# A change to a kernel

A Trainium2 kernel in raw Bass for eight cores. Each change is traced through the code before it is run; then its result is given, and at the end why.

## The inputs

From the reference program:

~~~python
D_MODEL = 2048
BATCH = 8
SEQ = 2048
DEPTH = 1
D_ATT = D_MODEL // 2
ATT_HEAD_DIM = 128
N_ATT_HEADS = D_ATT // ATT_HEAD_DIM
Q_BLOCK = 128
D_SSD = D_MODEL
SSD_HEAD_DIM = 64
N_SSD_HEADS = D_SSD // SSD_HEAD_DIM
SSD_GROUPS = 8
D_STATE = 128
CONV_K = 4
CHUNK = 128
D_XBC = D_SSD + 2 * SSD_GROUPS * D_STATE
D_MIX = D_ATT + D_SSD
PROJ_SIZES = (D_ATT, D_ATT, D_ATT, N_ATT_HEADS, D_ATT, D_SSD, D_XBC, N_SSD_HEADS)
D_PROJ = sum(PROJ_SIZES)
NORM_EPS = 1e-5
kernel_name = "fox_ssd_parallel_heads_deepnorm"
def setup_inputs(seed: int = 0) -> dict:
    key = jax.random.key(seed)
    ks = jax.random.split(key, 12)
    beta = (8.0 * DEPTH) ** -0.25
    x = jax.random.normal(ks[0], (BATCH, SEQ, D_MODEL), jnp.float32)
    w_in = jax.random.normal(ks[1], (DEPTH, D_MODEL, D_PROJ), jnp.float32) * D_MODEL ** -0.5
    b_forget = 2.0 + 0.5 * jax.random.normal(ks[2], (DEPTH, N_ATT_HEADS), jnp.float32)
    conv_w = jax.random.normal(ks[3], (DEPTH, CONV_K, D_XBC), jnp.float32) * CONV_K ** -0.5
    conv_b = 0.02 * jax.random.normal(ks[4], (DEPTH, D_XBC), jnp.float32)
    dt0 = jnp.exp(jax.random.uniform(ks[5], (DEPTH, N_SSD_HEADS), jnp.float32,
                                     math.log(1e-3), math.log(1e-1)))
    dt_bias = dt0 + jnp.log(-jnp.expm1(-dt0))
    a_log = jnp.log(jax.random.uniform(ks[6], (DEPTH, N_SSD_HEADS), jnp.float32, 1.0, 16.0))
    d_skip = 1.0 + 0.1 * jax.random.normal(ks[7], (DEPTH, N_SSD_HEADS), jnp.float32)
    ssd_norm_w = 1.0 + 0.1 * jax.random.normal(ks[8], (DEPTH, D_SSD), jnp.float32)
    w_out = jax.random.normal(ks[9], (DEPTH, D_MIX, D_MODEL), jnp.float32) * (D_MIX ** -0.5) * beta
    ln_g = 1.0 + 0.1 * jax.random.normal(ks[10], (DEPTH, D_MODEL), jnp.float32)
    ln_b = 0.02 * jax.random.normal(ks[11], (DEPTH, D_MODEL), jnp.float32)
    return {"x": x, "w_in": w_in, "b_forget": b_forget, "conv_w": conv_w, "conv_b": conv_b,
            "dt_bias": dt_bias, "a_log": a_log, "d_skip": d_skip, "ssd_norm_w": ssd_norm_w,
            "w_out": w_out, "ln_g": ln_g, "ln_b": ln_b}
~~~

## The kernel

This version passes the check below. Parts that the changes do not touch are left out, as marked.

~~~python
import math
import numpy as np
import concourse.bass as bass
import concourse.mybir as mybir
from concourse.bass_utils import run_bass_kernel_spmd
F32 = mybir.dt.float32
BF16 = mybir.dt.bfloat16
AF = mybir.ActivationFunctionType
ALU = mybir.AluOpType
L = 2048
D = 2048
NCORES = 8
SCALE = 1.0 / math.sqrt(128.0)
ALPHA = 2.0 ** 0.25
EPS = 1e-5
Q0, K0, V0, F0, ZA0, ZS0, XBC0, DT0 = 0, 1024, 2048, 3072, 3080, 4104, 6152, 10248
FM = ("xs0", "xs1", "B", "C", "k", "q")
def fm_cols(kind, i):
    return {"xs0": XBC0 + i * 256, "xs1": XBC0 + i * 256 + 128, "B": XBC0 + 2048 + i * 128,
            "C": XBC0 + 3072 + i * 128, "k": K0 + i * 128, "q": Q0 + i * 128}[kind]
def wpack_plan():
    offs = {}
    o = 0
    offs["fdt"] = o
    o += 16 * 64
    for i in range(8):
        for kind in FM:
            offs[(kind, i)] = o
            o += 2048
        for j in range(4):
            offs[("tok%d" % j, i)] = o
            o += 2048
    return offs, o
def make_wpack(w_in):
    offs, tot = wpack_plan()
    wp = np.zeros((128, tot), np.float32)
    w3 = w_in.reshape(16, 128, w_in.shape[1])
    blk = np.zeros((16, 128, 64), np.float32)
    blk[:, :, 0:8] = w3[:, :, F0:F0 + 8]
    blk[:, :, 32:64] = w3[:, :, DT0:DT0 + 32]
    wp[:, 0:1024] = blk.transpose(1, 0, 2).reshape(128, 1024)
    for i in range(8):
        for kind in FM:
            c = fm_cols(kind, i)
            o = offs[(kind, i)]
            wp[:, o:o + 2048] = w3[:, :, c:c + 128].transpose(1, 0, 2).reshape(128, 2048)
        t = np.concatenate([w3[:, :, V0 + i * 128:V0 + (i + 1) * 128], w3[:, :, ZA0 + i * 128:ZA0 + (i + 1) * 128],
                            w3[:, :, ZS0 + i * 256:ZS0 + (i + 1) * 256]], axis=2)
        for j in range(4):
            o = offs[("tok%d" % j, i)]
            wp[:, o:o + 2048] = t[4 * j:4 * j + 4].transpose(1, 0, 2).reshape(128, 2048)
    return wp
CP_FIELDS = [("prm", 8), ("dskip", 32), ("convw", 128), ("convb", 32), ("ident", 128), ("e127", 128),
             ("rst", 512), ("normw", 2048), ("lng", 2048), ("lnb", 2048)]
def cp_layout():
    offs = {}
    o = 0
    for n, w in CP_FIELDS:
        offs[n] = (o, w)
        o += w
    return offs, o
def make_cpack(b_forget, conv_w, conv_b, dt_bias, a_log, d_skip, ssd_norm_w, ln_g, ln_b):
    offs, tot = cp_layout()
    cp = np.zeros((128, tot), np.float32)
    def put(name, arr):
        o, w = offs[name]
        cp[:, o:o + w] = arr
    put("ident", np.eye(128, dtype=np.float32))
    e = np.zeros((128, 128), np.float32)
    e[127, :] = 1.0
    put("e127", e)
    rst = np.ones((128, 512), np.float32)
    rst[32:64, 0::128] = 0.0
    put("rst", rst)
    prm = np.zeros((128, 8), np.float32)
    prm[0:8, 0] = b_forget
    prm[32:64, 0] = dt_bias
    prm[:, 1] = 1.0
    prm[0:32, 1] = -1.0
    prm[32:64, 2] = a_log
    prm[:, 3] = -0.5
    prm[:, 4] = EPS
    put("prm", prm)
    put("dskip", np.tile(d_skip[None, :], (128, 1)))
    put("convw", conv_w.T.reshape(32, 128, 4).transpose(1, 0, 2).reshape(128, 128))
    put("convb", conv_b.reshape(32, 128).T)
    put("normw", np.tile(ssd_norm_w[None, :], (128, 1)))
    put("lng", np.tile(ln_g[None, :], (128, 1)))
    put("lnb", np.tile(ln_b[None, :], (128, 1)))
    return cp
NSLOT = 10
PROJ = (0, 1, 2)
SB, PV0, PV1, YB, CBK = 3, 4, 5, 6, 7
KORD = ("k", "xs0", "q", "xs1", "B", "C", "tok0", "tok1", "tok2", "tok3")
CONVS = ("xs0", "xs1", "B", "C")
OFF0 = (0, 0, 4, 12)
LAST = 31
def on_pe(s):
    return s < 4 or s == LAST
def unit_order():
    first = [("fdt", 0), ("k", 0), ("xs0", 0), ("q", 0), ("xs1", 0), ("tab", 0), ("k", 1), ("xs0", 1), ("q", 1),
             ("fdt", 1), ("xs1", 1), ("B", 0), ("B", 1), ("C", 0), ("tab", 1), ("C", 1)]
    first += [("tok%d" % tt, q) for q in (0, 1) for tt in range(4)]
    rest = []
    for s in range(2, 32):
        kinds = ["k", "xs0", "q", "xs1", "tok0", "B", "tok1", "C", "tok2", "tok3"]
        if s < 4:
            kinds = ["fdt"] + kinds[:4] + ["tab"] + kinds[4:]
        elif s % 4 == 0:
            kinds = ["k", "xs0", "q", "xs1", "B", "C", "tok0", "tok1", "tok2", "tok3"]
        rest += [(kind, s) for kind in kinds]
    return first + rest
UNITS = unit_order()
PLACE, UCOUNT, VORD, FORD, XORD = {}, {}, {}, {}, {}
def count_units():
    place = units = 0
    for u in UNITS:
        PLACE[u] = place
        place += 2 if u[0] == "tab" else 1
        if u[0] in ("xs0", "xs1", "B") and on_pe(u[1]):
            XORD[u] = len(XORD)
        if u[0] != "tab":
            units += 1
            UCOUNT[u] = units
        if u[0] in CONVS:
            VORD[u] = len(VORD)
        if u[0] in ("xs0", "xs1"):
            FORD[u] = len(FORD)
    for t in range(16):
        for n in range(4):
            PLACE[("out", t, n)] = place
            place += 1
count_units()
KEPT = {u: sum(w[1] % 4 < 3 for w in VORD if VORD[w] <= VORD[u]) for u in VORD}
def kept_before(v):
    return sum(w[1] % 4 < 3 for w in VORD if VORD[w] < v)
def nk(s):
    return 4 * (s % 4) + 4
ABASE = [sum(nk(x) for x in range(s)) for s in range(33)]
PRO_ACT = [(q, n) for q in range(4) for n in ("x", "e", "l", "cd", "de", "ea", "ln", "et") if q or n != "et"]
PRO_DVE = [(q, n) for q in range(4) for n in ("ab", "sp", "lg", "cy", "cs", "tk", "G", "gr", "df", "dt", "mx", "nb", "bo", "eb")
           if not (n == "cy" and q == 0) and not (n == "gr" and q == 3) and not (n in ("bo", "eb") and q == 0)]
PA = {k: n + 1 for n, k in enumerate(PRO_ACT)}
PD = {k: n + 1 for n, k in enumerate(PRO_DVE)}
def chunk(n):
    s = n // 4
    return s, s // 4, n % 16, n % 4
def states(n):
    return n + 1 - (n + 1) // 16
def offs(n):
    return n + 1 - (n // 16 + 1)
def slot_table():
    queue = list(range(10)) + [0, 1, 2, 3, 4, 5, 6, 10, 11, 12, 7, 8, 9]
    while len(queue) < 83:
        queue.append(queue[-13])
    before, held = {}, {}
    for n, k in enumerate(queue):
        before[n] = held.get(k)
        held[k] = n
    nth = [sum(q == queue[n] for q in queue[:n + 1]) for n in range(83)]
    return queue, before, nth
QUEUE, BEFORE, NTH = slot_table()
def tr_bank(x):
    return YB if x % 2 == 0 else CBK
def tr_ahead(n, bank):
    s = n // 4
    if n % 4 or s == 1 or not on_pe(s):
        return []
    steps = (0, 1) if s == 0 else (s,)
    return [u for u in XORD if u[1] in steps and tr_bank(XORD[u]) == bank]
def block_done(n):
    i, kind = n // 10, KORD[n % 10]
    return UCOUNT[("tok3" if kind[:3] == "tok" else kind, 4 * i + 3)]
def free_bank(place_of):
    kind = place_of[0]
    if kind == "out":
        return (("res", 4 * place_of[1] + place_of[2] + 1),)
    s = place_of[1]
    if kind == "fdt":
        return (("pro_act", PA[(s, "x")]),)
    if kind == "k":
        return (("kT", s + 1),)
    if kind == "q":
        return (("qT", s + 1),)
    if kind in CONVS:
        return (("acc", VORD[place_of] + 1),)
    t = 4 * s + int(kind[3:]) + 1
    return (("tz", t), ("gz", t))
FREE = {}
def count_banks():
    for u, place in PLACE.items():
        if u[0] == "tab":
            FREE[place] = (("pro_dve", PD[(u[1], "tk")]),)
            FREE[place + 1] = (("pro_act", PA[(u[1], "cd")]), ("pro_dve", PD[(u[1], "df")]))
        else:
            FREE[place] = free_bank(u)
count_banks()
UNIT = 3.46
STEP = 41.0
TILE = 20.8
GROUPS0 = [(0, 4), (4, 8), (8, 12), (12, 14)] + [(j, j + 1) for j in range(14, 24)]
GROUPS = [(4 * j, 4 * j + 4) for j in range(6)]
STREAM = [(0, 1), "k", (0, 2), (0, 3), "xs0", "q", "xs1", (1, 0), (1, 1), (1, 2), (1, 3), "B", "C",
          "tok0", "tok1", "tok2", "tok3", (2, 0), (2, 1), (2, 2), (2, 3)]
def mm(n):
    return n * 0.000421 + 0.0015
def act(n, scalars=0, total=False):
    return 0.19 + 0.095 * scalars + n * 0.000833 + (0.19 if total else 0.0)
def dve(n, scalars=0, mode=1):
    return (n / mode + 148) / 960.0 + 0.05 * scalars
def pool(n, two=True):
    return (0.6 if n == 1 else 0.2 if two else 0.35) + n * (0.0021 if two else 0.0011)
class Agenda:
    NOTICE = {"pe": 1.12, "act": 0.17, "dve": 0.17, "pool": 0.17, "sp": 0.22}
    def __init__(self):
        self.pieces = {}
    def add(self, eng, rank, length, piece, after=(), move=None):
        assert piece not in self.pieces, piece
        self.pieces[piece] = (eng, rank, length, [p for p in after if p is not None], move)
    def order(self):
        index = {p: n for n, p in enumerate(self.pieces)}
        left, then = {}, {p: [] for p in self.pieces}
        for p, (eng, rank, length, after, move) in self.pieces.items():
            left[p] = len(after)
            for x in after:
                then[x].append(p)
        ready = {p: 0.0 for p in self.pieces}
        open_ = {e: [] for e in self.NOTICE}
        free = {e: 0.0 for e in self.NOTICE}
        wire = {"pool": 0.0, "sp": 0.0}
        lists = {e: [] for e in self.NOTICE}
        for p in self.pieces:
            if not left[p]:
                open_[self.pieces[p][0]].append(p)
        while any(open_.values()):
            best = None
            for e, waiting in open_.items():
                if waiting:
                    t = max(free[e], min(ready[p] for p in waiting))
                    if best is None or t < best[0]:
                        best = (t, e)
            t, e = best
            can = [p for p in open_[e] if ready[p] <= t]
            p = min(can, key=lambda x: (self.pieces[x][1], index[x]))
            open_[e].remove(p)
            eng, rank, length, after, move = self.pieces[p]
            free[e] = end = t + length
            if move is not None:
                size, rate, late = move
                begin = max(end, wire[e])
                us = size / (rate * 1000.0)
                if e == "sp" and wire["pool"] > begin:
                    us += min(3.0 * us + 3.0, wire["pool"] - begin)
                wire[e] = begin + us
                end = begin + us + 1.6 + late
            elif e == "pe":
                end += 0.2 if p[0] not in ("unit", "out") or p[-1] in (3, 24) else 0.0
            else:
                end += 0.1 if e == "act" else 0.06
            lists[e].append(p)
            for x in then[p]:
                other = self.pieces[x][0]
                ready[x] = max(ready[x], end + (0.0 if e == other == "pe" else self.NOTICE[other]))
                left[x] -= 1
                if not left[x]:
                    open_[other].append(x)
        assert sum(len(v) for v in lists.values()) == len(self.pieces), "pieces come before themselves"
        return lists
def bank_readers(u):
    kind, s = u[0], u[-1]
    if kind == "tab":
        return [[("tab1", s)], [("cd", s), ("tab2", s)]]
    if kind == "fdt":
        return [[("px", s)]]
    if kind in ("k", "q"):
        return [[(kind, s)]]
    if kind in CONVS:
        return [[("conva", kind, s)]]
    if kind == "out":
        return [[("res", u[1], u[2])]]
    return [[("tokZ", kind, s), ("tokD", kind, s)]]
READERS = {}
for unit_, place_ in PLACE.items():
    for n_, pieces_ in enumerate(bank_readers(unit_)):
        READERS[place_ + n_] = pieces_
def plan():
    g = Agenda()
    add = g.add
    begun, rank_of = {}, {}
    t = 0.0
    for u in UNITS:
        rank_of[u] = t
        if u[0] != "tab":
            t += UNIT
        if u[0] == "tok3":
            if u[1] >= 2:
                t += 4.5
            begun[u[1] + 1] = t
    base = t
    begun[1] = begun[2]
    begun[0] = begun[2] - 4 * UNIT
    def x_piece(q, j):
        if (q, j) == (0, 0):
            return [("start", "act"), ("start", "dve")]
        return [("x3", j)] if q == 3 else [("first", STREAM.index((q, j)))]
    def block_piece(n):
        return ("first", STREAM.index(KORD[n])) if n < 10 else ("slab", n)
    def last_unit(n):
        k = KORD[n % 10]
        return ("unit", "tok3" if k[:3] == "tok" else k, 4 * (n // 10) + 3, 3)
    def tok_ready(kinds, s):
        return [("trc" if on_pe(s) else "tr", kind, s) for kind in kinds]
    def tables(q):
        return [("tab4", q)] + ([("et", q)] if q else [("ln", q)])
    def row_ready(s):
        return ("row", s % 4) if s < 8 else ("copy", s % 4)
    def att_end(s):
        return [("pv", s, nk(s) - 1)] if s >= 0 else []
# ... lines 319 to 344 left out
        prior = None
# ... lines 346 to 513 left out
        before = [last_unit(BEFORE[n])] if BEFORE[n] is not None else tables(3) + [("row", 3)]
        if i > 1 and k < 3:
            before.append(("tokD", ("tok3", "tok0", "tok3")[k], (4 * i - 3, 4 * i - 2, 4 * i - 2)[k]))
        add("pool", rank, 1.0, ("slab", n), before, (1 << 20, 300.0 if i > 1 else 230.0, 0.0))
    for n in range(10):
        add("pool", begun[14 + n] + 8, 1.0, ("wob", n), [("st_att", 9 + n)] + ([("wob", n - 2)] if n >= 2 else []),
            (1 << 20, 200.0, 0.0))
    for kb in range(24):
        if kb < 3:
            add("pool", begun[27] + 10 * kb, 1.0, ("wo", kb), [last_unit(BEFORE[80 + kb])], (1 << 20, 300.0, 0.0))
        elif kb < 14:
            m = kb - 2
            add("pool", begun[28 + m // 4] + m % 4, 1.0, ("wo", kb), [("unit", "tok3", 28 + m // 4, 3)], (1 << 20, 300.0, 0.0))
        else:
            add("sp", base - 60 + kb - 14, 0.5, ("wo", kb), [last_unit(70 + kb - 14), ("wob", kb - 14)], (1 << 19, 300.0, 0.0))
    late = [("st_att", 30), ("st_att", 31), ("st_y", 126), ("st_y", 127)]
    def mix(t):
        before = [("st_att", 28 + t // 4), ("st_y", 112 + t)]
        if t == 0:
            before += [("unit", "tok3", 28, 3)]
        elif t < 3:
            before += [("fin", "C", 31), ("fin", "B", 31)]
        else:
            before += [("out", t - 3, 3) + (GROUPS if t > 3 else GROUPS0)[-1]]
        add("sp", base - 70 if t == 0 else base + t * TILE - 40, 4.0, ("mix", t), before, (786432, 120.0, 6.0))
    def x_in(t):
        before = [("out_", t - 4)] if t >= 4 else [("unit", "tok3", 31, 3)] if t < 2 else late
        add("sp", base + t * TILE - 5, 0.5, ("x", t), before, (1 << 20, 300.0, 0.0))
    for t in range(3):
        mix(t)
    for t in range(4):
        x_in(t)
    add("sp", base + 16, 1.0, ("ln",), late, (2 << 20, 300.0, 0.0))
    for t in range(16):
        b = base + t * TILE
        for n in range(4):
            prior = READERS.get(PLACE[("out", t, n)] - 3, [])
            for a, c in (GROUPS if t else GROUPS0):
                add("pe", 1e6 + b + n * 5.2 + 0.05 * a, (c - a) * mm(512), ("out", t, n, a, c),
                    [("mix", t)] + [("wo", j) for j in range(a, c)] + list(prior))
                prior = [("out", t, n, a, c)]
            last = prior[0]
            add("dve", b + n * 5.2, dve(512) + 0.69, ("res", t, n), [last, ("x", t)] + ([("stat", t - 2)] if t >= 2 else []))
        if t < 15:
            add("dve", b + 21, 0.45, ("stat", t), [("res", t, n) for n in range(4)] + ([("norm", t - 2)] if t >= 2 else []))
            add("pool", b + 21, pool(1), ("rstd", t), [("stat", t)])
            add("dve", b + 22, dve(2048, 2, 2) + dve(2048), ("norm", t), [("rstd", t), ("ln",)])
            add("pool", b + 22, pool(2048), ("bias", t), [("norm", t)])
            add("sp", b + 23, 0.5, ("out_", t), [("bias", t)], (1 << 20, 300.0, 0.0))
            if t + 4 < 16:
                x_in(t + 4)
        else:
            add("dve", b + 21, 0.3, ("laststat",), [("res", t, n) for n in range(4)])
            add("act", b + 21, 0.3, ("lastsqrt",), [("laststat",)])
            add("dve", b + 22, 5.5, ("last",), [("lastsqrt",)])
            add("sp", b + 23, 1.5, ("last_",), [("last",)])
        if t + 3 < 16:
            mix(t + 3)
        if t == 13:
            add("act", b + 22, 1.6, ("table",), [("norm", 13)])
    return g.order()
class Gate:
    def __init__(self, e, sems):
        self.e = e
        self.sems = sems
        self.passed = {}
    def wait_ge(self, name, count):
        if count > self.passed.get(name, 0):
            self.passed[name] = count
            self.e.wait_ge(self.sems[name], count)
def build_program():
    nc = bass.Bass("TRN2", target_bir_lowering=False)
    woffs, wtot = wpack_plan()
    w0tot = 1024 + 10 * 2048
    coffs, ctot = cp_layout()
    x_tok = nc.dram_tensor("x_tok", [L, D], F32, kind="ExternalInput").ap()
    xT = nc.dram_tensor("xT", [4, 4, 128, 2048], F32, kind="ExternalInput").ap()
    wpack = nc.dram_tensor("wpack", [128, w0tot], F32, kind="ExternalInput").ap()
    whalf = nc.dram_tensor("whalf", [7, 10, 2, 128, 1024], F32, kind="ExternalInput").ap()
    w_out = nc.dram_tensor("w_out", [24, 2, 128, 1024], F32, kind="ExternalInput").ap()
    cpack = nc.dram_tensor("cpack", [128, ctot], F32, kind="ExternalInput").ap()
    out = nc.dram_tensor("out", [L, D], F32, kind="ExternalOutput").ap()
    mixd = nc.dram_tensor("mixd", [L, 3072], BF16, kind="Internal").ap()
    growd = nc.dram_tensor("growd", [16, 8, L], F32, kind="Internal").ap()
    arowd = nc.dram_tensor("arowd", [16, 16, 32, 128], F32, kind="Internal").ap()
    wob = nc.dram_tensor("wob", [10, 128, D], BF16, kind="Internal").ap()
    cur = [(nc.sbuf_base + 31) // 32 * 32]
    cnt = [0]
    def place(off, shape, dtype, name):
        cnt[0] += 1
        return nc.alloc_sbuf_tensor_at("%s_%d" % (name, cnt[0]), list(shape), dtype, offset=off)
    def alloc(shape, dtype, name):
        nb = int(np.prod(shape[1:])) * (2 if dtype == BF16 else 4)
        off = cur[0]
        cur[0] = (off + nb + 31) // 32 * 32
        assert cur[0] <= nc.sbuf_top, "SBUF overflow at %s: %d of %d" % (name, cur[0], nc.sbuf_top)
        return place(off, shape, dtype, name)
    def ring(n, shape, dtype, name):
        return [alloc(shape, dtype, name) for i in range(n)]
    xoff = cur[0]
    xq = [alloc([128, 16, 512], BF16, "xq") for _ in range(4)]
    slots = [alloc([128, 2048], BF16, "slab") for _ in range(NSLOT)]
    coff = cur[0]
    U = ring(3, [128, 515], F32, "u")
    ACC = ring(3, [128, 512], F32, "acc")
    cend = cur[0]
    cst = alloc([128, 200], F32, "cst")
    def cc(name, a=0, b=None, rows=128):
        o, w = coffs[name]
        return cst[0:rows, o + a:o + (w if b is None else b)]
    pr2 = alloc([128, 4], F32, "pr2")
    loff = cur[0]
    KT = ring(5, [128, 512], BF16, "kT")
    VV = ring(5, [128, 4, 130], BF16, "V")
    QT = ring(2, [128, 512], BF16, "qT")
    GZA = ring(2, [128, 4, 128], BF16, "gza")
    GZ = ring(2, [128, 4, 256], BF16, "gz")
    BTr = ring(2, [128, 512], BF16, "BT")
    CTr = ring(2, [128, 512], BF16, "CT")
    XSF = ring(2, [128, 512], BF16, "xsf")
    BTOK = ring(2, [128, 4, 128], BF16, "btok")
    XTOK = ring(2, [128, 4, 256], BF16, "xtok")
    TZ = ring(2, [128, 384], F32, "tz")
    HAL = [alloc([128, 4], F32, "hal") for i in range(4)]
    ROWB_OFF = cur[0]
    ROWB = ring(3, [128, 512], F32, "rowb")
    DEC = ring(2, [128, 512], BF16, "dec")
    assert cur[0] - ROWB_OFF == 8192
    CB = ring(2, [128, 128], BF16, "cb")
    XDD = ring(2, [128, 256], BF16, "xdd")
    xd = alloc([128, 256], F32, "xd")
    T1 = ring(3, [128, 256], F32, "t1")
    car = alloc([128, 256], F32, "carry")
    PRV = ring(2, [128, 256], BF16, "prev")
    SS = ring(4, [128, 2], F32, "ss")
    YN = ring(2, [128, 256], BF16, "yn")
    nw = alloc([128, 256], F32, "normw")
    GBC_OFF = cur[0]
    GBC = ring(2, [128, 512], F32, "gbc")
    TT = ring(2, [128, 512], F32, "T")
    PB = ring(3, [128, 512], BF16, "P")
    OA = ring(2, [128, 2, 130], F32, "oa")
    RI = ring(4, [128, 2], F32, "rinv")
    ATT = ring(2, [128, 4, 128], BF16, "att")
    G_tok = alloc([128, 16, 8], F32, "G_tok")
    boff = alloc([128, 24, 8], F32, "boff")
    etab = alloc([128, 16, 8], F32, "etab")
    gref = alloc([128, 4, 8], F32, "gref")
    ea = alloc([128, 16, 32], F32, "ea")
    cd = alloc([128, 16, 32], F32, "cd")
    dtde = alloc([128, 16, 32], F32, "dtde")
    nb = alloc([128, 16, 32], F32, "nb")
    st6 = alloc([128, 2, 24], F32, "st6")
    mv = alloc([128, 2, 4], F32, "mv")
    idb = alloc([128, 128], BF16, "idb")
    poff = cur[0]
    sp_, e_, cs = [alloc([64, 512], F32, "ptmp") for _ in range(3)]
    rst = alloc([64, 512], F32, "rst")
    idn = alloc([128, 256], F32, "idn")
    fdtw = alloc([128, 1024], BF16, "fdtw")
    tokt = alloc([128, 4, 128], F32, "tokt")
    tmp2 = alloc([128, 4, 32], F32, "tmp2")
    lend = cur[0]
    assert lend - poff >= 3 * 4096
    slots += [place(poff + k * 4096, [128, 2048], BF16, "slab") for k in range(3)]
    sf = place(GBC_OFF, [128, 1024], F32, "sf")
    sx = place(ROWB_OFF, [128, 2048], F32, "sx")
    wo = [slots[QUEUE[80 + n]] for n in range(3)]
    wo += [place(xoff + n * 4096, [128, 2048], BF16, "wo") for n in range(1, 12)]
    wo += [slots[QUEUE[70 + n]] for n in range(10)]
    mT = [(place(oa, [128, 16, 128], BF16, "mTa"), place(ob, [128, 8, 128], BF16, "mTb"))
          for oa, ob in ((xoff, poff + 3 * 4096), (coff, coff + 4096), (coff + 6144, coff + 6144 + 4096))]
    assert poff + 3 * 4096 + 2048 <= nc.sbuf_top and coff + 2 * 6144 <= cend
    o = (loff + 31) // 32 * 32
    xt = [place(xoff + (12 + 2 * k) * 4096, [128, D], F32, "xt") for k in range(2)]
    xt += [place(o + k * 8192, [128, D], F32, "xt") for k in range(2)]
    lng = place(o + 16384, [128, D], F32, "lng")
    lnb = place(o + 24576, [128, D], F32, "lnb")
    assert o + 32768 <= lend
    banks = [nc.alloc_psum_tensor("bank%d" % i, [128, 512], F32) for i in range(8)]
    order = plan()
    cw2 = cc("convw")
    cb2 = cc("convb")
    def conv_block(kind, i):
        return (2 * i, 2 * i + 1, 16 + i, 24 + i)[CONVS.index(kind)]
    def conv_out(kind, s):
        if kind == "B":
            return BTr[s % 2]
        if kind == "C":
            return CTr[s % 2]
        return XSF[FORD[(kind, s)] % 2]
    def tok_part(kind, s):
        if kind == "B":
            return BTOK[s % 2][:, :, :]
        return XTOK[s % 2][:, :, (0 if kind == "xs0" else 128):(128 if kind == "xs0" else 256)]
    def v4(ap2d):
        return ap2d.rearrange("p (a b) -> p a b", a=4)
    def wide(ap2d, n):
        return ap2d.unsqueeze(2).to_broadcast([128, 4, n])
    def halves(tile, src):
        return tile[:, :].rearrange("p (a w) -> p a w", a=2), src.rearrange("a p w -> p a w")
    def nth_load(s):
        return (s - 4 - s % 2) // 2 + 1
    def wait_tok(g, kinds, s):
        for kind in kinds:
            if on_pe(s):
                g.wait_ge("trc", XORD[(kind, s)] + 1)
            else:
                g.wait_ge("d_tr_%s%d" % (kind, s % 2), 16 * nth_load(s))
    def wait_tables(g, q):
        g.wait_ge("pro_act", PA[(q, "et" if q else "ln")])
        g.wait_ge("pro_dve", PD[(q, "eb" if q else "nb")])
    def wait_rows(g, i, q):
        if i < 2:
            g.wait_ge("d_row%d" % q, 32)
        else:
            g.wait_ge("d_rows%d" % q, 32)
    def wait_piece(g, q, j):
        if (q, j) == (0, 0):
            g.wait_ge("cast_act", 3)
            g.wait_ge("cast_dve", 3)
        else:
            g.wait_ge("d_xq%d_%d" % (q, j), 16)
    def wait_block(g, n):
        g.wait_ge("d_slot%d" % QUEUE[n], 16 * NTH[n])
    def wo_landed(kb):
        if kb >= 3:
            return "d_wo%d" % kb, 16
        return "d_slot%d" % QUEUE[80 + kb], 16 * NTH[80 + kb]
    def rows(i):
        return (slice(0, 1), [1, 128, 512]) if i < 2 else (slice(0, 16), [16, 8, 512])
    names = ["unit", "score", "pv", "cb", "y", "st", "trp", "tabT", "tabE", "out",
             "cast_act", "pro_act", "kT", "qT", "u", "acc", "tanh", "tz", "P", "dec", "sq", "prv", "trc", "sqrt",
             "cast_dve", "pro_dve", "fin", "gz", "T", "oam", "oaf", "att", "cbc", "mt", "car", "t1a", "t1",
             "rs1", "yn", "rinv", "res", "bn", "mean", "norm", "normed", "last", "setup",
             "halo", "hal", "mask", "sel", "xdd", "xd", "cm", "t1x", "uu", "rs2", "rstd", "bias",
             "d_cst", "d_sf", "d_sx0", "d_sx1", "d_tab", "d_nw", "d_ln"]
    names += ["tap%d" % k for k in range(3)]
    names += ["d_row%d" % q for q in range(4)] + ["d_rows%d" % q for q in range(4)]
    names += ["d_xq%d_%d" % (q, j) for q in range(4) for j in range(4) if (q, j) != (0, 0)]
    names += ["d_slot%d" % k for k in range(13)] + ["d_wo%d" % k for k in range(3, 24)]
    names += ["d_tr_%s%d" % (k, r) for k in ("xs0", "xs1", "B") for r in range(2)]
    names += ["d_rowb%d" % k for k in range(3)]
    names += ["d_%s%d" % (k, r) for k in ("gbc", "st_att", "st_y", "wob", "out") for r in range(2)]
    names += ["d_mT%d" % k for k in range(3)] + ["d_xt%d" % k for k in range(4)] + ["d_outq%d" % k for k in range(3)]
    sems = {n: nc.alloc_semaphore("s_" + n) for n in names}
    def pe_program(e):
        g = Gate(e, sems)
        def take_bank(place):
            for name, count in FREE.get(place - 3, ()):
                g.wait_ge(name, count)
            return banks[PROJ[place % 3]]
        for piece in order["pe"]:
            what = piece[0]
            if what == "unit":
                kind, s, j = piece[1:]
                i, q = s // 4, s % 4
                bk = take_bank(PLACE[(kind, s)])
                wait_piece(g, q, j)
                if kind[:3] == "tok":
                    n = 10 * i + 6 + j
                    tt = int(kind[3:])
                    wait_block(g, n)
                    sv = slots[QUEUE[n]][:, :].rearrange("p (k w) -> p k w", w=512)
                    for k in range(4):
                        ins = e.matmul(bk[:, :], xq[q][:, 4 * j + k, tt * 128:(tt + 1) * 128], sv[:, k, :],
                                       start=j == 0 and k == 0, stop=j == 3 and k == 3)
                else:
                    if kind == "fdt":
                        w, sl = 64, fdtw
                        g.wait_ge("cast_act", 1)
                        g.wait_ge("cast_dve", 1)
                    else:
                        w, n = 128, 10 * i + KORD.index(kind)
                        sl = slots[QUEUE[n]]
                        wait_block(g, n)
                    sv = sl[:, :].rearrange("p (k w) -> p k w", w=w)
                    for k in range(4):
                        ins = e.matmul(bk[0:w, :], sv[:, 4 * j + k, :], xq[q][:, 4 * j + k, :],
                                       start=j == 0 and k == 0, stop=j == 3 and k == 3)
                if j == 3:
                    ins.then_inc(sems["unit"], 1)
            elif what == "tr":
                kind, s = piece[1:]
                x = XORD[(kind, s)]
                v = banks[tr_bank(x)].bitcast(BF16)
                src = conv_out(kind, s)
                g.wait_ge("fin", VORD[(kind, s)] + 1)
                g.wait_ge("trc", x - 1)
                if s >= 2 and tr_bank(x) == YB:
                    g.wait_ge("t1", 4 * s)
                elif s >= 2:
                    g.wait_ge("cbc", 4 * s)
                    g.wait_ge("car", states(4 * s - 1))
                g.wait_ge("setup", 4)
                for c in range(4):
                    ins = e.transpose(v[:, c * 128:(c + 1) * 128], src[:, c * 128:(c + 1) * 128], idb[:, :])
                ins.then_inc(sems["trp"], 1)
            elif what == "tabT":
                q = piece[1]
                bk = take_bank(PLACE[("tab", q)])
                g.wait_ge("d_tab", 32)
                g.wait_ge("pro_dve", PD[(q, "cs")])
                for c in range(4):
                    e.transpose(bk[:, c * 128:c * 128 + 64], cs[:, c * 128:(c + 1) * 128], idn[0:64, 0:64])
                    ins = e.transpose(bk[:, c * 128 + 64:c * 128 + 128], sp_[:, c * 128:(c + 1) * 128], idn[0:64, 0:64])
                ins.then_inc(sems["tabT"], 1)
            elif what == "tabE":
                q = piece[1]
                bk = take_bank(PLACE[("tab", q)] + 1)
                g.wait_ge("pro_dve", PD[(q, "tk")])
                e.matmul(bk[:, 0:256], idn[:, 128:256], tokt[:, :, 0:64], start=True, stop=True).then_inc(sems["tabE"], 1)
            elif what == "score":
                s, kb = piece[1:]
                q, a, j = s % 4, ABASE[s] + kb, kb - 4 * (s % 4)
                c0 = max(j, 0) * 128
                if a > 0:
                    if kb > 4 * q or kb == 0:
                        g.wait_ge("T", 4 * s + max(j, 0))
                    else:
                        g.wait_ge("P", a)
                g.wait_ge("qT", s + 1)
                g.wait_ge("kT", s - q + kb // 4 + 1)
                kt = KT[(s - q + kb // 4) % 5]
                e.matmul(banks[SB][:, c0:512], kt[:, (kb % 4) * 128:(kb % 4 + 1) * 128], QT[s % 2][:, c0:512],
                         start=True, stop=True).then_inc(sems["score"], 1)
            elif what == "pv":
                s, kb = piece[1:]
                q, a, j = s % 4, ABASE[s] + kb, kb - 4 * (s % 4)
                v = VV[(s - q + kb // 4) % 5]
                p = PB[a % 3]
                if j < 0:
                    g.wait_ge("P", a + 1)
                else:
                    g.wait_ge("mask", 4 * s + j + 1)
                g.wait_ge("tz", 4 * (s - q + kb // 4) + kb % 4 + 1)
                g.wait_ge("setup", 4)
                if kb == 0:
                    g.wait_ge("oaf", 2 * s)
                if j == 0 and q > 0:
                    g.wait_ge("oam", 2 * (s - s // 4))
                for b in ((0, 1) if j < 2 else (1,)):
                    for jj in (2 * b, 2 * b + 1):
                        if jj < j:
                            continue
                        first = (kb == 0 or kb == 4 * q) and jj == 2 * b
                        final = (kb == 4 * q - 1 and jj == 2 * b + 1) or (j == 2 * b + 1 and jj == j)
                        ins = e.matmul(banks[PV0 + b][:, (jj % 2) * 130:(jj % 2) * 130 + 129],
                                       p[:, jj * 128:(jj + 1) * 128], v[:, kb % 4, 0:129], start=first, stop=final)
                ins.then_inc(sems["pv"], 1)
            elif what == "cb":
                n = piece[1]
                s, i, c, cq = chunk(n)
                ck = slice(cq * 128, (cq + 1) * 128)
                g.wait_ge("fin", VORD[("B", s)] + 1)
                g.wait_ge("fin", VORD[("C", s)] + 1)
                g.wait_ge("cbc", n)
                g.wait_ge("car", states(n - 1))
                for u in tr_ahead(n, CBK):
                    g.wait_ge("trc", XORD[u] + 1)
                e.matmul(banks[CBK][:, 0:128], BTr[s % 2][:, ck], CTr[s % 2][:, ck], start=True,
                         stop=True).then_inc(sems["cb"], 1)
            elif what == "ya" or (what == "y" and piece[1] % 16 == 0):
                n = piece[1]
                s, i, c, cq = chunk(n)
                mt, x_ = DEC[n % 2], XTOK[s % 2]
                g.wait_ge("mt", n + 1)
                wait_tok(g, ("xs0", "xs1"), s)
                g.wait_ge("t1", n)
                for u in tr_ahead(n, YB):
                    g.wait_ge("trc", XORD[u] + 1)
                for h in range(4):
                    ins = e.matmul(banks[YB][:, h * 64:(h + 1) * 64], mt[:, h * 128:(h + 1) * 128],
                                   x_[:, cq, h * 64:(h + 1) * 64], start=h == 0, stop=h == 3 and c == 0)
                if c == 0:
                    ins.then_inc(sems["y"], 1)
            elif what == "y":
                n = piece[1]
                s, i, c, cq = chunk(n)
                ck = slice(cq * 128, (cq + 1) * 128)
                g.wait_ge("prv", states(n - 1))
                e.matmul(banks[YB][:, 256:512], CTr[s % 2][:, ck], PRV[n % 2][:, :], start=False,
                         stop=True).then_inc(sems["y"], 1)
            elif what == "st":
                n = piece[1]
                s, i, c, cq = chunk(n)
                g.wait_ge("xdd", states(n))
                wait_tok(g, ("B",), s)
                g.wait_ge("cbc", n + 1)
                e.matmul(banks[CBK][:, 128:384], BTOK[s % 2][:, cq, :], XDD[n % 2][:, :], start=True,
                         stop=True).then_inc(sems["st"], 1)
            elif what == "out":
                t, n, a, b = piece[1:]
                bk = take_bank(PLACE[("out", t, n)])
                ma, mb = mT[t % 3]
                g.wait_ge("d_mT%d" % (t % 3), 32 * (t // 3 + 1))
                for j in range(a, b):
                    name, count = wo_landed(j)
                    g.wait_ge(name, count)
                    ins = e.matmul(bk[:, :], ma[:, j, :] if j < 16 else mb[:, j - 16, :],
                                   wo[j][:, n * 512:(n + 1) * 512], start=j == 0, stop=j == 23)
                if b == 24:
                    ins.then_inc(sems["out"], 1)
# ... lines 917 to 1368 left out
        def load_x(q, j):
            e.dma_start(out=xq[q][:, 4 * j:4 * j + 4, :],
                        in_=xT[q, j].rearrange("p (a b) -> p a b", b=512)).then_inc(sems["d_xq%d_%d" % (q, j)], 16)
# ... lines 1372 to 1483 left out
        def wait_late():
            g.wait_ge("att", 64)
            g.wait_ge("yn", 128)
            g.wait_ge("d_st_att0", 256)
            g.wait_ge("d_st_att1", 256)
            g.wait_ge("d_st_y0", 1024)
            g.wait_ge("d_st_y1", 1024)
# ... lines 1491 to 1640 left out
~~~

## The check

Each version is built for the chip and then run in the instruction-level simulator with its race detector on. The run must end, and the outputs must be finite and agree with the reference within bounds. A version can fail by a data race, a semaphore race, a deadlock, NaN or inf, wrong values, a read of memory that it has not written, or a refusal by the build. The simulator fills memory that was never written with NaN and refuses most reads of bytes that still belong to an earlier tile.

## Change 1, to the kernel above

~~~diff
--- before.py
+++ after.py
@@ -96,7 +96,7 @@
 OFF0 = (0, 0, 4, 12)
 LAST = 31
 def on_pe(s):
-    return s < 4 or s == LAST
+    return s < 2 or s == LAST
 def unit_order():
     first = [("fdt", 0), ("k", 0), ("xs0", 0), ("q", 0), ("xs1", 0), ("tab", 0), ("k", 1), ("xs0", 1), ("q", 1),
              ("fdt", 1), ("xs1", 1), ("B", 0), ("B", 1), ("C", 0), ("tab", 1), ("C", 1)]
~~~

### Trace

1. The single hunk changes `on_pe(s)` from `s < 4 or s == LAST` to `s < 2 or s == LAST`. At module level it touches `XORD` (hence `tr_bank`, `tr_ahead` and `trc` counts). In the plan it touches the piece names from `tok_ready`. In the programs it touches `wait_tok`, which chooses between `trc` and `d_tr_xs0/xs1/B` 0 and 1. Steps 2 and 3 move from TensorE transposes to the loading path guarded by `d_tr_*`. Buffers concerned are `XTOK`, `BTOK`, `XSF`, `BTr`, and banks `YB` and `CBK`.

2. `XORD` by hand. From `first`: xs0,0 = 0; xs1,0 = 1; xs0,1 = 2; xs1,1 = 3; B,0 = 4; B,1 = 5. Steps 2 to 30 add nothing. Step 31 gives xs0 = 6, xs1 = 7, B = 8, where there used to be 12, 13 and 14. Parities are unchanged, so step 31 keeps its banks: YB, CBK, YB.

3. Does the shortened `trc` sequence hang TensorE? In `tr`, x = 6 waits `trc` ≥ 5 and x = 8 waits ≥ 7. Nine transposes supply those if copies follow the same table. `tr_ahead(0, YB)` lists xs0,0, xs0,1 and B,0, with a largest wait of 5. `tr_ahead(8, ...)` and `tr_ahead(12, ...)` return an empty list because `on_pe` is now false. In the printed lines no `trc` count exceeds the supply.

4. Is the plan consistent? `tok_ready` returns `("tr", kind, s)` for s = 2 and 3. The additions of those pieces and the issuing code lie in omitted lines of `plan` and `sp_program`. They cannot be checked; the printed branch makes the load piece the producer.

5. What does a reader of step 2 wait for? `wait_tok` executes `g.wait_ge("d_tr_%s%d" % (kind, s % 2), 16 * nth_load(s))`, with `return (s - 4 - s % 2) // 2 + 1`. For s = 2 this is (2 - 4 - 0) // 2 + 1 = -1 + 1 = 0. For s = 3 it is (3 - 4 - 1) // 2 + 1 = 0. Both counts are therefore 0.

6. Could `Gate` still order something at count 0? Its test is `if count > self.passed.get(name, 0)`. With 0 > 0 false, no instruction is emitted. The waits of steps 2 and 3 vanish.

7. Does another wait cover the read? Chunk n = 8 has s = 2, cq = 0, and `ya` reads `x_ = XTOK[0]`. It waits `mt` ≥ 9, `t1` ≥ 8 and an empty `tr_ahead`. `mt` names the masked table in `DEC`, and `t1` 8 concerns chunks 0 to 7. Neither visibly shows that the new step 2 transposes landed in `XTOK[0]`. The earlier contents there are step 0's tokens, so a read that runs ahead takes stale, initialized data rather than NaN.

8. `st` for n = 8 reads `BTOK[0]` after `wait_tok(g, ("B",), 2)`, also empty. Its remaining waits are `xdd` ≥ `states(8)` = 9 and `cbc` ≥ 9. The first could carry an order for xs data only if its own producer waited on the load, but the shared helper gives that producer nothing; B is separate in any case. The Trainium skill's DMA page says that only the full 16 on the completion semaphore shows all data has landed. Planned order on the agenda is a timing estimate and does not replace it.

9. Middle trip: s = 4 computes nth 1 and waits 16, although step 2 would have supplied the first 16 on `d_tr_xs00`. The load of step 4 would bring 32. From s = 4 onward every wait is one load short. At s = 30, nth is 26 // 2 + 1 = 14, while loads at 2, 4, ..., 30 make 15. The reader can thus pass on the previous load's increment. This comes after step 2.

10. Does the shortfall cause a hang? Waits only became lower than their supply, so these waits do not block. No new buffer, shape or operand appears in the printed text, so space is unaffected.

11. Ranking: the first fault is at n = 8, where TensorE reads of `XTOK[0]` and `BTOK[0]` have no wait on the transfers that write them. It does not depend on timing if the detector works by ordering. The off-by-one load counts come next, and stale values would be the numerical consequence. The forecast is a data race; the unseen issuing lines leave some room for a different first report.

Verdict before the run: it fails with a data race (chance of passing: 3 in 100).

### Result

The version failed with a data race.

~~~text
RaceCondition: Single-core race (core 0)
READ(xtok_47_89) without proper synchronization with prior op WRITE(xtok_47_89) that updates s_d_tr_xs10 to 16, but this READ only waited on s_d_tr_xs10 >= 0. The prior op is SDMA packets on HWDGE queue of SP (qSPDynamicHW) engines 0,1,2,3,4,5,6,7,8,9,10,11,12,13,14,15 (#36 on engine 0).
Prior Instruction I-24259 :  SP DmaTransposeAnt out=[dt.bfloat16@xtok_47_89_set+128:[[1024, 128], [256, 4], [1, 128]]] in=[dt.bfloat16@xsf_44_86_set:[[512, 128], [1, 512]]] tile_src_rows=16 tile_src_cols=128  update:S[s_d_tr_xs10]+=16
Current Instruction I-21196 :  PL TensorTensor out=[dt.bfloat16@xdd_62_104_set:[[256, 128], [1, 256]]] in=[dt.bfloat16@xtok_47_89_set:[[1024, 128], [1, 256]], dt.float32@dtde_99_141_set+256:[[512, 128], [1, 4], [0, 64]]] op=AluOpType.mult  update:S[s_xdd]++1
~~~

## Trying a fix

Steps 5 and 6 found it: s_d_tr_xs10 >= 0 is the vanished step-2 wait for xs1, here before Pool's s_xdd product reads XTOK[0]. Step 9's short counts share the cause: nth_load still starts at step 4. It must count the loads that on_pe now leaves to SP.

~~~diff
--- before.py
+++ after.py
@@ -714,5 +714,5 @@
         return tile[:, :].rearrange("p (a w) -> p a w", a=2), src.rearrange("a p w -> p a w")
     def nth_load(s):
-        return (s - 4 - s % 2) // 2 + 1
+        return sum(not on_pe(x) and x % 2 == s % 2 for x in range(s + 1))
     def wait_tok(g, kinds, s):
         for kind in kinds:
~~~

Steps 2 and 3 now wait for 16, step 4 for 32, step 30 for 240 and step 29 for 224, matching the loads of each parity, so every shared token wait covers its own load. The shift changes nothing for TensorE steps 0, 1 and 31. The main risk is a left-out line that fixes the old boundary by a constant, for instance where XSF, BTr or a token buffer is reused; that would show as a second race or a deadlock. Chance of passing: 70 in 100.

The patched version passed the check.

The pass bears out that the new counts cure the fault, with loads on steps 2 and 3 kept; by the count, each wait asks for its own load and no later one. The lines that issue the loads, and any other callers of `nth_load`, are left out, so that the counts match them rests on the pass. Neither risk the forecast named, a race or a deadlock from a left-out line, showed; the forecast was guessing at such lines. The patch gives up no part of the change, and the printed lines show no other place to mend. The patched version was not run on a chip.

## Why change 1 failed

The deciding rule is the counting in the code: a wait on a `d_tr_*` semaphore has to ask for 16 times the number of loads on it, up to and including the load whose data is read. Before the change, steps 2 and 3 were on TensorE and `trc` guarded them, so counting from step 4 was right.

A chip would be exposed too: the Trainium skill's DMA page says that only the full 16 means all data has landed, so the multiply can read step 0's tokens (not run).

The trace in hindsight. The forecast was right, and steps 5 and 6 decided it. Step 11 is false in one place: "the first fault is at n = 8, where TensorE reads of `XTOK[0]` and `BTOK[0]`". The reported read is Pool's `xdd` multiply, also at chunk 8, since its offset 256 in `dtde` is 8 * 32; the TensorE reads share the empty wait and are likely unordered too. Step 8 rested on unprinted lines for the `xdd` producer, and the message confirms that it had no wait on the load above 0. Step 4 left the issue of the loads open; I-24259 shows that SP issues one. Step 9's count one load short (14 against 15 at step 30) recounts correctly and is absent from the patched version.

To carry over. When a predicate moves steps from one producer to another, recompute every helper that counts the new producer's completions, for the first moved step and for the steps after it. A count of 0 in a wait wrapper like `Gate` means no wait at all.
